# Placement of the hidden-activation high/low split inside the FFN pair join, on the Scalar and Vector engines

A Trainium2 kernel in raw Bass, reviewed for correctness before it was run.

## The reference

~~~python
import math
import jax, jax.numpy as jnp
from jax import lax
import numpy as np
D_MODEL = 1024
BATCH = 1
SEQ = 512
DEPTH = 4
DEC_BATCH = 8
DEC_SEQ = 1
PAST_LEN = 256
PAGE_SIZE = 128
N_MIXERS = 3
POOL_WINDOWS = (2, 4, 8, 16)
N_POOL_GROUPS = len(POOL_WINDOWS)
POOL_GROUP = D_MODEL // N_POOL_GROUPS
POOL_HIST = max(POOL_WINDOWS) - 1
CONV_WIDTH = 31
CONV_HIST = CONV_WIDTH - 1
N_HEADS = 8
HEAD_DIM = D_MODEL // N_HEADS
QK_DIM = HEAD_DIM // 2
D_FF = -(-8 * D_MODEL // (3 * 256)) * 256
QBLOCK = 128
NORM_EPS = 1e-6
MASK_VALUE = -1e30
N_POOL_LAYERS = len(range(0, DEPTH, N_MIXERS))
N_CONV_LAYERS = len(range(1, DEPTH, N_MIXERS))
N_ATTN_LAYERS = len(range(2, DEPTH, N_MIXERS))
kernel_name = "pool_conv_diffattn_hybrid_step"
def rmsnorm(x, g):
    xf = x.astype(jnp.float32)
    y = xf * lax.rsqrt(jnp.mean(xf * xf, axis=-1, keepdims=True) + NORM_EPS)
    return (y * g.astype(jnp.float32)).astype(x.dtype)
def layernorm(x, g, b):
    xf = x.astype(jnp.float32)
    mu = jnp.mean(xf, axis=-1, keepdims=True)
    xc = xf - mu
    y = xc * lax.rsqrt(jnp.mean(xc * xc, axis=-1, keepdims=True) + NORM_EPS)
    return (y * g.astype(jnp.float32) + b.astype(jnp.float32)).astype(x.dtype)
def alibi_slopes():
    return jnp.exp2(-8.0 * jnp.arange(1, N_HEADS + 1, dtype=jnp.float32) / N_HEADS)
def pool_mix(u, n_hist, w, scale):
    B, L, D = u.shape
    T = L - n_hist
    uf = u.astype(jnp.float32)
    cs = jnp.concatenate([jnp.zeros((B, 1, D), jnp.float32), jnp.cumsum(uf, axis=1)], axis=1)
    hi = np.arange(n_hist + 1, L + 1)
    diffs = []
    for g, win in enumerate(POOL_WINDOWS):
        lo = np.maximum(hi - win, 0)
        cnt = (hi - lo).astype(np.float32)
        sl = slice(g * POOL_GROUP, (g + 1) * POOL_GROUP)
        mean = (cs[:, hi, sl] - cs[:, lo, sl]) / cnt[None, :, None]
        diffs.append(mean - uf[:, n_hist:, sl])
    d = jnp.stack(diffs, axis=2)
    y = jnp.einsum('btgc,gcd->btgd', d, w.astype(jnp.float32)).reshape(B, T, D)
    return (y * scale.astype(jnp.float32)).astype(u.dtype)
def conv_module(h, hist, w_in, b_in, dw, dw_b, ln_g, ln_b, w_out, b_out):
    a = h @ w_in + b_in
    glu = a[..., :D_MODEL] * jax.nn.sigmoid(a[..., D_MODEL:])
    full = jnp.concatenate([hist, glu], axis=1)
    c = lax.conv_general_dilated(full, dw[:, None, :], window_strides=(1,), padding='VALID',
                                 dimension_numbers=('NWC', 'WIO', 'NWC'),
                                 feature_group_count=D_MODEL) + dw_b
    c = jax.nn.silu(layernorm(c, ln_g, ln_b))
    y = c @ w_out + b_out
    return y, full[:, -CONV_HIST:]
def swiglu(h, w_gate, w_up, w_down):
    return (jax.nn.silu(h @ w_gate) * (h @ w_up)) @ w_down
def diff_project(h, w_qkv, q_norm, k_norm):
    B, T, _ = h.shape
    q, k, v = jnp.split(h @ w_qkv, 3, axis=-1)
    q = rmsnorm(q.reshape(B, T, N_HEADS, 2, QK_DIM), q_norm)
    k = rmsnorm(k.reshape(B, T, N_HEADS, 2, QK_DIM), k_norm)
    v = v.reshape(B, T, N_HEADS, HEAD_DIM)
    return q, k, v
def diff_core(q, k, v, q_pos, k_pos, lam):
    s = jnp.einsum('bqhcd,bkhcd->bhcqk', q, k).astype(jnp.float32) * (QK_DIM ** -0.5)
    dist = (q_pos[:, None] - k_pos[None, :]).astype(jnp.float32)
    s = s - alibi_slopes()[None, :, None, None, None] * dist
    s = jnp.where(dist >= 0, s, MASK_VALUE)
    p = jax.nn.softmax(s, axis=-1)
    a = p[:, :, 0] - lam * p[:, :, 1]
    return jnp.einsum('bhqk,bkhd->bqhd', a.astype(v.dtype), v)
def diff_output(o, subln, w_o, lambda_init):
    B, T = o.shape[:2]
    o = rmsnorm(o, subln) * (1.0 - lambda_init)
    return o.reshape(B, T, D_MODEL) @ w_o
def setup_inputs(seed: int = 0) -> dict:
    key = jax.random.key(seed)
    ks = iter(jax.random.split(key, 40))
    f32 = jnp.float32
    def nrm(shape, scale):
        return jax.random.normal(next(ks), shape, f32) * scale
    n_pages = PAST_LEN // PAGE_SIZE
    n_used = DEC_BATCH * n_pages
    n_phys = n_used + n_used // 4
    perm = jax.random.permutation(next(ks), n_phys)
    page_table = perm[:n_used].reshape(DEC_BATCH, n_pages).astype(jnp.int32)
    return {
        "x_prompt": nrm((BATCH, SEQ, D_MODEL), 1.0),
        "x_sample": nrm((DEC_BATCH, DEC_SEQ, D_MODEL), 1.0),
        "state_pool": nrm((N_POOL_LAYERS, DEC_BATCH, POOL_HIST, D_MODEL), 1.0),
        "state_conv": nrm((N_CONV_LAYERS, DEC_BATCH, CONV_HIST, D_MODEL), 0.5),
        "cache_k": nrm((N_ATTN_LAYERS, n_phys, PAGE_SIZE, N_HEADS, 2, QK_DIM), 1.0),
        "cache_v": nrm((N_ATTN_LAYERS, n_phys, PAGE_SIZE, N_HEADS, HEAD_DIM), 1.0),
        "page_table": page_table,
        "norm_mix": 1.0 + nrm((DEPTH, D_MODEL), 0.05),
        "norm_ffn": 1.0 + nrm((DEPTH, D_MODEL), 0.05),
        "pool_w": nrm((N_POOL_LAYERS, N_POOL_GROUPS, POOL_GROUP, POOL_GROUP), POOL_GROUP ** -0.5),
        "pool_scale": 1.0 + nrm((N_POOL_LAYERS, D_MODEL), 0.1),
        "conv_w_in": nrm((N_CONV_LAYERS, D_MODEL, 2 * D_MODEL), D_MODEL ** -0.5),
        "conv_b_in": nrm((N_CONV_LAYERS, 2 * D_MODEL), 0.01),
        "conv_dw": nrm((N_CONV_LAYERS, CONV_WIDTH, D_MODEL), CONV_WIDTH ** -0.5),
        "conv_dw_b": nrm((N_CONV_LAYERS, D_MODEL), 0.01),
        "conv_ln_g": 1.0 + nrm((N_CONV_LAYERS, D_MODEL), 0.05),
        "conv_ln_b": nrm((N_CONV_LAYERS, D_MODEL), 0.01),
        "conv_w_out": nrm((N_CONV_LAYERS, D_MODEL, D_MODEL), D_MODEL ** -0.5),
        "conv_b_out": nrm((N_CONV_LAYERS, D_MODEL), 0.01),
        "attn_w_qkv": nrm((N_ATTN_LAYERS, D_MODEL, 3 * D_MODEL), D_MODEL ** -0.5),
        "attn_q_norm": 1.0 + nrm((N_ATTN_LAYERS, QK_DIM), 0.05),
        "attn_k_norm": 1.0 + nrm((N_ATTN_LAYERS, QK_DIM), 0.05),
        "attn_lq1": nrm((N_ATTN_LAYERS, QK_DIM), 0.1),
        "attn_lk1": nrm((N_ATTN_LAYERS, QK_DIM), 0.1),
        "attn_lq2": nrm((N_ATTN_LAYERS, QK_DIM), 0.1),
        "attn_lk2": nrm((N_ATTN_LAYERS, QK_DIM), 0.1),
        "attn_subln": 1.0 + nrm((N_ATTN_LAYERS, HEAD_DIM), 0.05),
        "attn_w_o": nrm((N_ATTN_LAYERS, D_MODEL, D_MODEL), D_MODEL ** -0.5),
        "ffn_w_gate": nrm((DEPTH, D_MODEL, D_FF), D_MODEL ** -0.5),
        "ffn_w_up": nrm((DEPTH, D_MODEL, D_FF), D_MODEL ** -0.5),
        "ffn_w_down": nrm((DEPTH, D_FF, D_MODEL), D_FF ** -0.5),
    }
def reference(x_prompt, x_sample, state_pool, state_conv, cache_k, cache_v, page_table,
              norm_mix, norm_ffn, pool_w, pool_scale,
              conv_w_in, conv_b_in, conv_dw, conv_dw_b, conv_ln_g, conv_ln_b, conv_w_out, conv_b_out,
              attn_w_qkv, attn_q_norm, attn_k_norm, attn_lq1, attn_lk1, attn_lq2, attn_lk2,
              attn_subln, attn_w_o, ffn_w_gate, ffn_w_up, ffn_w_down):
    xp, xs = x_prompt, x_sample
    Bp, Tp, _ = xp.shape
    Bs, Ts, _ = xs.shape
    past = page_table.shape[1] * PAGE_SIZE
    pool_p, pool_s, conv_p, conv_s = [], [], [], []
    kp_rows, vp_rows, ks_rows, vs_rows = [], [], [], []
    ia = ib = ic = 0
    for i in range(DEPTH):
        kind = i % N_MIXERS
        hp = rmsnorm(xp, norm_mix[i])
        hs = rmsnorm(xs, norm_mix[i])
        if kind == 0:
            yp = pool_mix(hp, 0, pool_w[ia], pool_scale[ia])
            full_s = jnp.concatenate([state_pool[ia], hs], axis=1)
            ys = pool_mix(full_s, POOL_HIST, pool_w[ia], pool_scale[ia])
            pool_p.append(hp[:, -POOL_HIST:])
            pool_s.append(full_s[:, -POOL_HIST:])
            ia += 1
        elif kind == 1:
            cargs = (conv_w_in[ib], conv_b_in[ib], conv_dw[ib], conv_dw_b[ib],
                     conv_ln_g[ib], conv_ln_b[ib], conv_w_out[ib], conv_b_out[ib])
            yp, hist_p = conv_module(hp, jnp.zeros((Bp, CONV_HIST, D_MODEL), hp.dtype), *cargs)
            ys, hist_s = conv_module(hs, state_conv[ib], *cargs)
            conv_p.append(hist_p)
            conv_s.append(hist_s)
            ib += 1
        else:
            lambda_init = 0.8 - 0.6 * math.exp(-0.3 * i)
            lam = (jnp.exp(jnp.sum(attn_lq1[ic].astype(jnp.float32) * attn_lk1[ic].astype(jnp.float32)))
                   - jnp.exp(jnp.sum(attn_lq2[ic].astype(jnp.float32) * attn_lk2[ic].astype(jnp.float32)))
                   + lambda_init)
            q, k, v = diff_project(hp, attn_w_qkv[ic], attn_q_norm[ic], attn_k_norm[ic])
            nb = Tp // QBLOCK
            qb = q.reshape(Bp, nb, QBLOCK, N_HEADS, 2, QK_DIM).transpose(1, 0, 2, 3, 4, 5)
            posb = jnp.arange(Tp).reshape(nb, QBLOCK)
            kpos = jnp.arange(Tp)
            ob = lax.map(lambda a: diff_core(a[0], k, v, a[1], kpos, lam), (qb, posb))
            o = ob.transpose(1, 0, 2, 3, 4).reshape(Bp, Tp, N_HEADS, HEAD_DIM)
            yp = diff_output(o, attn_subln[ic], attn_w_o[ic], lambda_init)
            kp_rows.append(k)
            vp_rows.append(v)
            qn, kn, vn = diff_project(hs, attn_w_qkv[ic], attn_q_norm[ic], attn_k_norm[ic])
            k_past = cache_k[ic][page_table].reshape(Bs, past, N_HEADS, 2, QK_DIM)
            v_past = cache_v[ic][page_table].reshape(Bs, past, N_HEADS, HEAD_DIM)
            k_all = jnp.concatenate([k_past, kn.astype(k_past.dtype)], axis=1)
            v_all = jnp.concatenate([v_past, vn.astype(v_past.dtype)], axis=1)
            os_ = diff_core(qn, k_all, v_all, past + jnp.arange(Ts), jnp.arange(past + Ts), lam)
            ys = diff_output(os_, attn_subln[ic], attn_w_o[ic], lambda_init)
            ks_rows.append(kn)
            vs_rows.append(vn)
            ic += 1
        xp = xp + yp
        xs = xs + ys
        xp = xp + swiglu(rmsnorm(xp, norm_ffn[i]), ffn_w_gate[i], ffn_w_up[i], ffn_w_down[i])
        xs = xs + swiglu(rmsnorm(xs, norm_ffn[i]), ffn_w_gate[i], ffn_w_up[i], ffn_w_down[i])
    return (xp, xs, jnp.stack(pool_p), jnp.stack(pool_s), jnp.stack(conv_p), jnp.stack(conv_s),
            jnp.stack(kp_rows), jnp.stack(vp_rows), jnp.stack(ks_rows), jnp.stack(vs_rows))
_drawn_inputs = setup_inputs
def setup_inputs(seed=0):
    import zlib
    import numpy as np
    out = dict(_drawn_inputs(seed))
    spreads = {}
    factors = {'conv_b_in': 5.381,
     'conv_dw_b': 5.619,
     'conv_ln_b': 8.0,
     'conv_b_out': 6.76,
     'attn_q_norm': 3.366,
     'attn_lq1': 4.852,
     'attn_lk1': 200.0,
     'attn_lq2': 61.032,
     'attn_lk2': 64.0,
     'attn_subln': 3.813}
    for name, (base, spread) in spreads.items():
        noise = np.random.default_rng([zlib.crc32(name.encode()), seed]).standard_normal(out[name].shape)
        drawn = base * np.exp(spread * noise) if base else spread * noise
        out[name] = __import__('jax').numpy.asarray(drawn.astype(out[name].dtype))
    for name, factor in factors.items():
        out[name] = (out[name] * factor).astype(out[name].dtype)
    return out
~~~

## The kernel before

This version passed the check below.

Parts that the change does not touch are left out, as marked.

~~~python
import math
from contextlib import ExitStack
import numpy as np
import concourse.bass as bass
from concourse import mybir
F32 = mybir.dt.float32
F32R = mybir.dt.float32r
I32 = mybir.dt.int32
ALU = mybir.AluOpType
ACT = mybir.ActivationFunctionType
AX = mybir.AxisListType
P = 128
D = 1024
KT = D // P
SEQ, DEC = 512, 8
T = SEQ + DEC
HALF = T // 2
FF = 2816
FT = FF // P
HEADS, QK = 8, 64
PAST, PAGE = 256, 128
WINDOWS = (2, 4, 8, 16)
HIST_P, HIST_C, TAPS = 15, 30, 31
EPS = 1e-6
LAMBDA_INIT = 0.8 - 0.6 * math.exp(-0.3 * 2)
SCALE = QK ** -0.5
TAIL_P = HIST_P + DEC
TAIL_C = HIST_C + DEC
FH = 11
PLAIN = 4
PAIRS_OF = (range(0, FH - PLAIN), range(FH - PLAIN, 2 * FH - PLAIN))
PAIRS = 2 * FH - PLAIN
LOADS, DOWN, DOWN_M = [], [], []
_u, _m = 2 * PLAIN, 2 * PLAIN
LOADS += [("unit", n, n) for n in range(_u)]
for _pairs in PAIRS_OF:
    LOADS += [("pair", _j, g) for _j in _pairs for g in range(2)]
    DOWN.append(_u)
# ... lines 39 to 41 left out
FFN_UNITS, FFN_TILES = _u, _m
UNIT_LOAD = {at_[1]: l for l, at_ in enumerate(LOADS) if at_[0] == "unit"}
PAIR_LOAD = {at_[1]: l for l, at_ in enumerate(LOADS) if at_[0] == "pair" and at_[2] == 0}
ORDER = [("pool0", 2, 8), ("ffn0", FFN_UNITS, FFN_TILES), ("conv_in", 16, 16), ("conv_out", 8, 8),
         ("ffn1", FFN_UNITS, FFN_TILES), ("qkv", 24, 24), ("w_o", 8, 8),
         ("ffn2", FFN_UNITS, FFN_TILES), ("pool1", 2, 8), ("ffn3", FFN_UNITS, FFN_TILES)]
UNIT, TILE = {}, {}
# ... lines 49 to 52 left out
UNITS = _u
V_MIX, V_FFN, V_PSCALE, V_BIN, V_DWB, V_LNG, V_LNB, V_BOUT, V_DW, V_QN, V_KN, V_SUB = (
    0, 32, 64, 80, 96, 104, 112, 120, 128, 376, 377, 378)
C_ID, C_BLK, C_DIST, C_POS, C_SEL, C_HALF, C_DIAG = 0, 128, 256, 768, 1024, 1056, 1058
N_CONST = C_DIAG + 32
BAND = P + max(WINDOWS)
B_MAIN, B_EDGE, B_HIST, B_SMP, B_OWN = 0, 4 * BAND, 4 * BAND + 64, 4 * BAND + 96, 4 * BAND + 104
N_BAND = B_OWN + KT
SS, ROOT, RSTD = 0, 5, 10
def sample_row(b, h=0):
    return 32 * (b % 4) + HEADS * (b // 4) + h
KEY_BANKS = DEC * HEADS // 2
TURN_BANK = (0, 1, 2, 0, 1, 2, 3, 1)
# ... lines 66 to 96 left out
XIN = {1: 0, 2: 1, 3: 2, 4: 3, 5: 4, 7: 5}
PIECES = (((0, 0), (P, 1)), ((0, 2),), ((0, 3),))
MIX = {"pool0": 0, "conv": 9, "attn": 17, "pool1": 26}
VEC_LOADS = (8, 7)
DVE_TILES, POOL_TILES, PE_TILES = (1, 3), (0, 2), (4, 5, 6, 7)
SHIFTS, ROUNDS = 4, 8
ZW = SEQ + SHIFTS * (ROUNDS - 1)
TAPS_IN_LOOP = (0, 4, 10, 17, 23, 30, 46, 62)
PRODUCTS_IN_LOOP = (4, 12, 20, 28, 36, 44, 56, 62)
BY_SP = 8
DIAGONALS_AT = (1, 6, 11, 20)
STORED = {"pool0": 2, "conv": 4, "attn": 4 + 2 * HEADS, "pool1": 6 + 2 * HEADS, "end": 4 + 2 * HEADS + 2 * KT}
# ... lines 109 to 135 left out
def trunk_step(nc, x_prompt, x_sample, state_pool, state_conv, cache_k, cache_v, page_table,
# ... lines 137 to 143 left out
    with ctx:
# ... lines 145 to 251 left out
        POOL_IN = ((x_rows, xs_rows, hist_rows, band_c, stage), (x_turned, xs_l, hist_l, band_l, rows_l))
# ... lines 253 to 307 left out
        R = P
# ... lines 309 to 330 left out
        acc = nc.alloc_psum_tensor("acc", [P, 4, 512], F32)
        pair = nc.alloc_psum_tensor("pair", [P, 2, 512], F32)
        bank6 = nc.alloc_psum_tensor("bank6", [P, 512], F32)
        bank7 = nc.alloc_psum_tensor("bank7", [P, 512], F32)
        bank = [bank6, bank7]
        def sem(name):
            return ctx.enter_context(nc.semaphore(name))
# ... lines 338 to 390 left out
        XS = ((xn0, xn0_hi, xn0_lo, slice(0, 4)), (xn0, xn0_hi, xn0_lo, slice(4, 8)), (xt, xt_hi, xt_lo, 1),
              (xt, xt_hi, xt_lo, 0), (xt, xt_hi, xt_lo, 2))
        XS = [(own[:, k], hi[:, k], lo[:, k]) for own, hi, lo, k in XS]
        XS += [(xn1[:, 4:8], late_hi[:, 1], late_lo[:, 1]), (xt3[:], late_hi[:, 0], late_lo[:, 0])]
        X_SUMMED = (0, 0, 2, 1, 4, 0, 3)
        X_READ = (1, 3, 3, 2, 4, 0, 3)
        BLOCK_W = [(t[:, 0, :], t[:, 1, :]) for t in (block0, block1, block2)]
        BLOCK_W += [(w_hi[b // 2][:, b % 2 * 512:b % 2 * 512 + 512], w_lo[b // 2][:, b % 2 * 512:b % 2 * 512 + 512]) for b in range(4)]
        EARLY_W = [(t[:, 0, :], t[:, 1, :]) for t in early]
        W_SUM = (None, None, 1, 0, 2, 3, None)
# ... lines 401 to 419 left out
        TP = {"start": 0, "conv": 12, "pool1": 18, "end": 34}
# ... lines 421 to 546 left out
        def _(pe):
# ... lines 548 to 705 left out
            def ffn(layer):
# ... lines 707 to 721 left out
                def seven_blocks(j, tiles_done):
                    J = PAIRS * layer + j
# ... lines 724 to 751 left out
                for half in range(2):
                    for j in PAIRS_OF[half]:
                        seven_blocks(j, m0 + DOWN_M[half])
                    if half and layer >= 2:
# ... lines 756 to 1089 left out
        def _(act):
# ... lines 1091 to 1168 left out
                    split(At(0))
                    take_tile(6, 4, bank6[:])
                act.wait_ge(smp_ready, q + 1)
                act.activation(mix_hi[:, :, SEQ:T], smp_diff[:], ACT.Copy).then_inc(mix_hi_ok, 1)
                high(2)
                high(3)
                if q == 0:
                    split(At(1))
                next_tile(0)
                next_tile(1)
                high(4)
                high(5)
                if q == 0:
                    take_tile(7, 5, bank7[:])
                next_tile(2)
                next_tile(3)
                high(6)
                high(7)
                if q == 0:
                    take_tile(8, 6, bank6[:])
                    take_tile(9, 7, bank7[:])
                    take_batch(10, vec[:, P:2 * P], bank6[:, 0:P])
                    take_batch(11, vec[:, 2 * P:379], bank7[:, 0:123])
                next_tile(4)
                next_tile(5)
                high_next(6)
                high_next(7)
                squares(r, At(6), 6)
                split(At(u + 3))
                squares(r, At(7), 7)
            def take_tile(n, k, src):
                take_batch(n, x[:, k, 0:SEQ], src)
            def ffn(layer):
                u, m0, r = UNIT[f"ffn{layer}"], TILE[f"ffn{layer}"], 2 * layer + 1
                token_scale(r)
                if layer == 0:
                    act.wait_ge(lam_sums, 2)
                    act.activation(lam_tmp[:, QK:QK + 2], lam_tmp[:, QK:QK + 2], ACT.Exp).then_inc(lam_exps, 1)
                if layer == 2:
                    act.wait_ge(stored, 16 * STORED["attn"])
                if layer % 3 == 0:
                    act.wait_ge(state_ready, 2 * (layer // 3) + 2)
                def x_high(b):
                    act.wait_ge(x_scaled, layer + 1)
                    if X_SUMMED[b]:
                        act.wait_ge(x_summed, 4 * layer + X_SUMMED[b])
                    own, hi, _ = XS[b]
                    act.activation(hi, own, ACT.Copy).then_inc(xs_hi_ok, 1)
                def high(j, b):
                    q, J = raw_of_pair(layer, j), PAIRS * layer + j
                    if b < 2:
                        act.wait_ge(landed[q.slot(4)], (q.turn(4).v + 1) * 16)
                    elif b == 6:
                        act.wait_ge(landed[(q + 1).slot(4)], ((q + 1).turn(4).v + 1) * 16)
                    else:
                        act.wait_ge(w_summed, 4 * J + (3, 1, 2, 4)[b - 2])
                    act.activation(block_w(j, b)[0], block_of(b, q), ACT.Copy).then_inc(blk_hi, 1)
                def h_high(f):
                    act.wait_ge(h_ready, FT * layer + f + 1)
                    act.activation(h_hi[:, f % FH, :], h2[:], ACT.Copy).then_inc(h_hi_ok, 1)
                def copy_begun(J, b):
                    act.wait_ge(blk_done, 7 * J + b + 1)
                    if J:
                        act.wait_ge(joined, 4 * J - 3 + b // 2)
                    if J == PAIRS * layer and b == 0:
                        act.wait_ge(sg_ready, FT * layer + PLAIN)
                    act.activation(begun[b // 2][:], pair[:, J % 2, 0:HALF], ACT.Copy).then_inc(begun_ok, 1)
                for c in range(PLAIN):
                    n, f = At(u + 2 * c), FT * layer + c
                    if c + 1 < PLAIN:
                        split(n + 2)
                    else:
                        for b in range(3):
                            high(0, b)
                    act.wait_ge(evacuated, m0 + 2 * c + 1)
                    act.activation(silu2[:], gate_n[:], ACT.Silu).then_inc(sg_ready, 1)
                    if c + 2 == PLAIN:
                        x_high(1)
                        x_high(2)
                    if c + 1 < PLAIN:
                        split(n + 3)
                    else:
                        for b in (3, 4):
                            high(0, b)
                        x_high(4)
                        act.wait_ge(units_done, u + 2 * PLAIN)
                        x_high(5)
                        copy_begun(PAIRS * layer, 0)
                        high(0, 5)
                        x_high(6)
                        high(0, 6)
                    if c + 1 < PLAIN:
                        h_high(c)
                    if c + 3 == PLAIN:
                        x_high(0)
                    if c + 2 == PLAIN:
                        x_high(3)
                def join(j, ahead, last):
                    J, f = PAIRS * layer + j, PLAIN + j
                    for b in range(7):
                        if b == 6:
                            if j == 0:
                                copy_begun(J + 1, 0)
                            act.wait_ge(joined, 4 * J + 4)
                            act.activation(silu2[:, HALF:T], silu2[:, HALF:T], ACT.Silu).then_inc(sg_ready, 1)
                        if b in (0, 2, 4) and (b or j > 1):
                            copy_begun(J, b)
                        else:
                            act.wait_ge(blk_done, 7 * J + b + 1)
                        if b == 4:
                            if j == 0:
                                ahead(2)
                                ahead(3)
                            act.wait_ge(joined, 4 * J + 1)
                            act.activation(silu2[:, 0:HALF], silu2[:, 0:HALF], ACT.Silu)
                        if b == (0 if j else 2) and j != PAIRS_OF[1][0]:
                            h_high(f - 1)
                        if j or b not in (2, 3):
                            ahead(b)
                    if last:
                        h_high(f)
                gain = {0: V_MIX + 8, 1: V_MIX + 16, 2: None, 3: None}[layer]
                def down_first():
                    for c in range(KT):
                        n = At(u + DOWN[0] + 2 * c)
                        if c + 1 < KT:
                            split(n + 2, 768)
                            split(n + 3, 640)
                        else:
                            j = PAIRS_OF[1][0]
                            for b in range(3):
                                high(j, b)
                            act.wait_ge(units_done, n.start + 1)
                            for b in (3, 4):
                                high(j, b)
                            act.wait_ge(units_done, n.start + 2)
                            for b in (5, 6):
                                high(j, b)
                def down(i):
                    for c in range(4):
                        n, m = at(u + DOWN[1] + 2 * c, 8, i), at(c, 4, i)
                        last = i != 0 and c == 3 if layer >= 2 else False
                        if n.i is not None or n.start + 2 < UNITS:
                            split(n + 2, 1024 if layer < 2 and c == 3 or last else 768)
                        if layer >= 2 and i + c:
                            take_turned(layer, m.start - 1)
                        if layer == 2 and m.start == KT - 1:
                            updated(r + 1, m0 + DOWN_M[1], m, c, gain)
                        if n.i is not None or n.start + 3 < UNITS:
                            split(n + 3, 1024 if layer < 2 and c == 3 or last else 640)
                        if layer < 2 or layer == 2 and m.start < KT - 1:
                            updated(r + 1, m0 + DOWN_M[1], m, c, gain)
                for half in range(2):
                    for j in PAIRS_OF[half]:
                        last = j == PAIRS_OF[half][-1]
                        def ahead(b):
                            if not last:
                                high(j + 1, b)
                            elif b in (4, 6):
                                split(At(u + DOWN[half] + b // 2 - 2), (768, 640)[b // 2 - 2])
                        join(j, ahead, last)
                    if half == 0:
                        down_first()
                    elif layer < 2:
                        with act.Fori(0, 2) as i:
                            down(i)
                    else:
                        if layer == 2:
                            act.wait_ge(h_lo_ok, 3 * FT)
                        for i in range(2):
                            down(i)
                        if layer == 3:
                            take_turned(layer, KT - 1)
            def take_turned(layer, m):
                tb = TP["pool1" if layer == 2 else "end"] + 2 * m
                cols = slice(m * P, (m + 1) * P)
                if layer == 2:
                    take_batch(tb, x_turned[:, :, cols], bank6[:, :].rearrange("p (b c) -> p b c", b=4))
                    take_batch(tb + 1, xs_l[:, cols], bank7[0:DEC, 0:P])
                else:
                    take_batch(tb, y_sb[:, m, 0:SEQ], bank6[:, :])
                    take_batch(tb + 1, y_sb[0:DEC, m, SEQ:SEQ + P], bank7[0:DEC, 0:P])
            def conv_mixer():
                u, m0 = UNIT["conv_in"], TILE["conv_in"]
                token_scale(2)
                def tap(w, i):
                    return vec[:, V_DW + w * KT + i:V_DW + w * KT + i + 1]
                def products(f0, f1):
                    for f in range(f0, min(f1, TAPS * len(POOL_TILES))):
                        t, w = divmod(f, TAPS)
                        i = POOL_TILES[t]
                        if w == 0:
                            act.wait_ge(glu_ready, i + 1)
                            act.activation(conv[:, i, 0:SEQ], glu[:, i, 0:SEQ], ACT.Identity, scale=tap(0, i),
                                           bias=vec[:, V_DWB + i:V_DWB + i + 1]).then_inc(prod_ready, 1)
                        else:
                            p = (TAPS - 1) * t + w - 1
                            if p >= 3:
                                act.wait_ge(prod_added, p - 2)
                            act.activation(prod_p[:, p % 3, :], glu[:, i, w:w + SEQ], ACT.Copy, scale=tap(w, i)).then_inc(prod_ready, 1)
                def take_sum(j, summed):
                    k = PE_TILES[j]
                    act.wait_ge(tile_stacked, j + 1)
                    act.activation(conv[:, k, 0:SEQ], summed[:], ACT.Identity,
                                   bias=vec[:, V_DWB + k:V_DWB + k + 1]).then_inc(conv_pe_ready, 1)
                for i in range(KT):
                    n = At(u + 2 * i)
                    split(n + 2)
                    if i:
                        products(PRODUCTS_IN_LOOP[i - 1], (PRODUCTS_IN_LOOP[i - 1] + PRODUCTS_IN_LOOP[i]) // 2)
                    split(n + 3)
                    if i == 6:
                        take_sum(0, bank6)
                    if i == 7:
                        take_sum(1, bank7)
                    act.wait_ge(evacuated, m0 + 2 * i + 2)
                    if i >= 2:
                        act.wait_ge(glu_ready, i - 1)
                    act.activation(gate_s[:, i % 2, :], act_in[:, 1, :], ACT.Sigmoid,
                                   bias=vec[:, V_BIN + KT + i:V_BIN + KT + i + 1]).then_inc(gate_ready, 1)
                    if i in (1, 2):
                        for b in range(2 * i - 2, 2 * i):
                            take_batch(TP["conv"] + b, hist_c[:, 2 * b:2 * b + 2, :, 0:HIST_C],
                                       bank[b % 2][:, 0:480].rearrange("p (k b j) -> p k b j", k=2, b=DEC))
                    products((PRODUCTS_IN_LOOP[i - 1] + PRODUCTS_IN_LOOP[i]) // 2 if i else 0, PRODUCTS_IN_LOOP[i])
                act.wait_ge(glu_ready, KT)
                act.wait_ge(tile_stacked, 2)
                for f in range(BY_SP, 16):
                    to, src = shift(3, f)
                    act.dma_start(to, src).then_inc(glu_in_act, 16)
                act.wait_ge(stored, 16 * STORED["pool0"])
# ... lines 1400 to 1558 left out
        def _(dve):
# ... lines 1560 to 1684 left out
            def ffn(layer):
# ... lines 1686 to 1689 left out
                if layer % 3 == 0:
                    dve.wait_ge(state_ready, 2 * (layer // 3) + 2)
                def scaled(k):
                    g = vec[:, V_FFN + 8 * layer + k:V_FFN + 8 * layer + k + 1]
                    for h, to in enumerate((xn0, xn1)):
                        cols = slice(h * HALF, (h + 1) * HALF)
                        last = dve.scalar_tensor_tensor(to[:, k, :], x[:, k, cols], g, rstd[:, cols], ALU.mult, ALU.mult)
                    return last
                def x_low(b):
                    dve.wait_ge(xs_hi_ok, 7 * layer + b + 1)
                    if X_READ[b]:
                        dve.wait_ge(x_summed, 4 * layer + X_READ[b])
                    own, hi, lo = XS[b]
                    dve.tensor_tensor(lo, own, hi.bitcast(F32), ALU.subtract).then_inc(xs_lo_ok, 1)
                def w_sum_2(j):
                    q, J = raw_of_pair(layer, j), PAIRS * layer + j
                    gate, up = (raw[:, (q + g).slot(4), :] for g in range(2))
                    for g in range(2):
                        dve.wait_ge(landed[(q + g).slot(4)], ((q + g).turn(4).v + 1) * 16)
                    if J:
                        dve.wait_ge(blk_lo, 7 * J - 2)
                    dve.tensor_tensor(w_sum[:, 0, :], up[:, 0:512], up[:, 512:1024], ALU.add).then_inc(w_summed, 1)
                    dve.tensor_tensor(w_sum[:, 2, :], gate[:, 0:512], up[:, 0:512], ALU.subtract).then_inc(w_summed, 1)
                    dve.wait_ge(w_summed, 4 * J + 1)
                    dve.tensor_tensor(w_sum[:, 1, :], w_sum[:, 0, :], gate[:, 0:512], ALU.subtract).then_inc(w_summed, 1)
                def w_sum_4(j):
                    q, J = raw_of_pair(layer, j), PAIRS * layer + j
                    dve.wait_ge(w_summed, 4 * J + 3)
                    if J:
                        dve.wait_ge(blk_lo, 7 * J - 1)
                    dve.tensor_tensor(w_sum[:, 3, :], raw[:, q.slot(4), 512:1024], w_sum[:, 1, :], ALU.subtract).then_inc(w_summed, 1)
                def low(j, b):
                    dve.wait_ge(blk_hi, 7 * (PAIRS * layer + j) + b + 1)
                    hi, lo = block_w(j, b)
                    dve.tensor_tensor(lo, block_of(b, raw_of_pair(layer, j)), hi.bitcast(F32), ALU.subtract).then_inc(blk_lo, 1)
                def h_low(f):
                    dve.wait_ge(h_hi_ok, FT * layer + f + 1)
                    dve.tensor_tensor(h_lo[:, f % FH, :], h2[:], h_hi[:, f % FH, :].bitcast(F32), ALU.subtract).then_inc(h_lo_ok, 1)
                for c in range(PLAIN):
                    n, f = At(u + 2 * c), FT * layer + c
                    if c + 1 == PLAIN:
                        w_sum_2(0)
                        w_sum_4(0)
                    dve.wait_ge(units_done, n.start + 1)
                    if c:
                        dve.wait_ge(sg_ready, f)
                    dve.tensor_tensor(halves(gate_n[:]), accumulator(At(0)), halves(rstd[:]), ALU.mult).then_inc(evacuated, 1)
                    if c + 1 < PLAIN:
                        split(n + 2)
                    else:
                        for b in range(4):
                            low(0, b)
                    if c == 0:
                        for k in range(4):
                            scaled(k)
                    if c + 2 == PLAIN:
                        x_low(1)
                        x_low(2)
                    if c == 1:
                        dve.wait_ge(x_scaled, layer + 1)
                        dve.wait_ge(stored, 16 * STORED[("pool0", "conv", "attn", "pool1")[layer]])
                        for to, a, b, made in ((xt[:, 0], xn1[:, 0:4], xn0[:, 0:4], 0), (xt[:, 1], xn1[:, 4:8], xt[:, 0], 1),
                                         (xt3[:], xn0[:, 4:8], xt[:, 1], 2), (xt[:, 2], xn1[:, 4:8], xn1[:, 0:4], 0)):
                            if made:
                                dve.wait_ge(x_summed, 4 * layer + made)
                            dve.tensor_tensor(to, a, b, ALU.subtract).then_inc(x_summed, 1)
                    dve.wait_ge(units_done, n.start + 2)
                    dve.tensor_tensor(halves(up2[:]), accumulator(At(1)), halves(rstd[:]), ALU.mult).then_inc(evacuated, 1)
                    if c + 1 == PLAIN:
                        low(0, 4)
                        x_low(4)
                        for b in (5, 6):
                            x_low(b)
                            low(0, b)
                    dve.wait_ge(sg_ready, f + 1)
                    dve.wait_ge(evacuated, m0 + 2 * c + 2)
                    dve.tensor_tensor(h2[:], up2[:], silu2[:], ALU.mult).then_inc(h_ready, 1)
                    if c + 1 < PLAIN:
                        split(n + 3)
                        h_low(c)
                    else:
                        w_sum_2(1)
                    if c == 0:
                        for k in range(4, KT):
                            last = scaled(k)
                        last.then_inc(x_scaled, 1)
                    if c + 3 == PLAIN:
                        x_low(0)
                    if c + 2 == PLAIN:
                        x_low(3)
                def join(j, ahead, last):
                    J, f = PAIRS * layer + j, PLAIN + j
                    gate_0, only_t1, gate_1 = (block_bank(J, b) for b in (1, 3, 5))
                    for b in range(7):
                        dve.wait_ge(blk_done, 7 * J + b + 1)
                        if b == 1:
                            dve.wait_ge(begun_ok, 3 * J + 1)
                            dve.tensor_tensor(silu2[:, 0:HALF], gate_0, begun[0][:], ALU.add).then_inc(joined, 1)
                        if b == 3:
                            dve.wait_ge(begun_ok, 3 * J + 2)
                            dve.tensor_tensor(with_t1[:], only_t1, begun[1][:], ALU.add).then_inc(joined, 1)
                        if b == 4:
                            dve.wait_ge(begun_ok, 3 * J + 3)
                            dve.tensor_tensor(up_1, only_t1, begun[2][:], ALU.add).then_inc(joined, 1)
                        if b == 5:
                            dve.wait_ge(joined, 4 * J + 2)
                            dve.tensor_tensor(silu2[:, HALF:T], gate_1, with_t1[:], ALU.add).then_inc(joined, 1)
                        if b == 6:
                            dve.wait_ge(sg_ready, FT * layer + f + 1)
                            dve.wait_ge(joined, 4 * J + 3)
                            dve.tensor_tensor(h2[:, HALF:T], up_1, silu2[:, HALF:T], ALU.mult)
                            dve.tensor_tensor(h2[:, 0:HALF], block_bank(J, 6), silu2[:, 0:HALF], ALU.mult).then_inc(h_ready, 1)
                        ahead(b)
                        if not last and b == (0 if j else 3):
                            w_sum_4(j + 1)
                        if b == (0 if j else 2) and j != PAIRS_OF[1][0]:
                            h_low(f - 1)
                        if b == 5 and j + 2 <= PAIRS_OF[j >= PAIRS_OF[1][0]][-1]:
                            w_sum_2(j + 2)
                    if last:
                        h_low(f)
                gain = {0: V_MIX + 8, 1: V_MIX + 16, 2: None, 3: None}[layer]
                def down_first():
                    for c in range(KT):
                        n = At(u + DOWN[0] + 2 * c)
                        j = PAIRS_OF[1][0]
                        if c + 1 < KT:
                            split(n + 2, 768)
                        else:
                            w_sum_2(j)
                            w_sum_4(j)
                            for b in range(5):
                                low(j, b)
                        dve.wait_ge(units_done, n.start + 2)
                        dve.tensor_tensor(halves(x[:, c, :]), accumulator(At(c)), halves(x[:, c, :]), ALU.add).then_inc(evacuated, 1)
                        if c + 1 < KT:
                            split(n + 3, 640)
                        else:
                            for b in (5, 6):
                                low(j, b)
                            w_sum_2(j + 1)
                def down(i):
                    for c in range(4):
                        n, m = at(u + DOWN[1] + 2 * c, 8, i), at(c, 4, i)
                        last = i != 0 and c == 3 if layer >= 2 else False
                        if n.i is not None or n.start + 2 < UNITS:
                            split(n + 2, 1024 if layer < 2 and c == 3 or last else 768)
                        dve.wait_ge(units_done, (n + 2).v)
                        out = tile_of(x, m) if layer < 3 else x_out[:, c, :]
                        dve.tensor_tensor(halves(out), accumulator(At(c)), halves(tile_of(x, m)), ALU.add)\
                           .then_inc(evacuated, 1)
                        if n.i is not None or n.start + 3 < UNITS:
                            if layer == 2 and n.i is None and m.start == KT - 1:
                                dve.wait_ge(sq_ready, 48)
                                dve.wait_ge(sq_added, 47)
                                dve.tensor_tensor(sqacc[:], sqacc[:], sq[:, 1, :], ALU.add).then_inc(sq_added, 1)
                            split(n + 3, 1024 if layer < 2 and c == 3 or last else 640)
                        if gain is not None:
                            next_low(XIN[r + 1], m, gain)
                for half in range(2):
                    for j in PAIRS_OF[half]:
                        last = j == PAIRS_OF[half][-1]
                        def ahead(b):
                            if not last:
                                low(j + 1, b)
                            elif b in (4, 6):
                                split(At(u + DOWN[half] + b // 2 - 2), (768, 640)[b // 2 - 2])
                        join(j, ahead, last)
                    if half == 0:
                        if layer == 0:
                            lambdas()
                        down_first()
                    elif layer < 2:
                        with dve.Fori(0, 2) as i:
                            down(i)
                    else:
                        for i in range(2):
                            down(i)
            def conv_mixer():
                u, m0 = UNIT["conv_in"], TILE["conv_in"]
                dve.wait_ge(rstd_ready, 3)
                step(dve.memset(glu[:, :, 0:HIST_C], 0.0))
                n = SHIFTS * KT * (ROUNDS - 1)
                by_shift = taps_t[:].rearrange("p s r i -> p r s i")
                step(dve.tensor_copy(by_shift[:, 0:ROUNDS - 1], vec[:, V_DW:V_DW + n].rearrange(
                    "p (r s i) -> p r s i", r=ROUNDS - 1, s=SHIFTS)[:, :, :, PE_TILES[0]:KT]))
                step(dve.memset(by_shift[:, ROUNDS - 1], 0.0))
                dve.tensor_copy(by_shift[:, ROUNDS - 1, 0:SHIFTS - 1], vec[:, V_DW + n:V_DW + TAPS * KT].rearrange(
                    "p (s i) -> p s i", s=SHIFTS - 1)[:, :, PE_TILES[0]:KT]).then_inc(taps_ready, 1)
                def taps(f0, f1):
                    for f in range(f0, f1):
                        t, w = divmod(f, TAPS)
                        i = DVE_TILES[t]
                        tap = vec[:, V_DW + w * KT + i:V_DW + w * KT + i + 1]
                        tap_sum = pair[:, t % 2, :]
                        out = conv[:, i, 0:SEQ] if w == TAPS - 1 else tap_sum
                        if w == 0:
                            ins = dve.tensor_scalar(out, glu[:, i, 0:SEQ], tap, vec[:, V_DWB + i:V_DWB + i + 1], ALU.mult, ALU.add)
                        else:
                            ins = dve.scalar_tensor_tensor(out, glu[:, i, w:w + SEQ], tap, tap_sum, ALU.mult, ALU.add)
                        if w < TAPS - 1:
                            step(ins)
                        else:
                            ins.then_inc(conv_dve_ready, 1)
                for i in range(KT):
                    n = At(u + 2 * i)
                    dve.wait_ge(units_done, (n + 1).v)
                    if i:
                        dve.wait_ge(glu_ready, i)
                    dve.tensor_tensor(halves(act_in[:, 0, :]), accumulator(At(0)), halves(rstd[:]), ALU.mult).then_inc(evacuated, 1)
                    split(n + 2)
                    if i >= 2:
                        taps(TAPS_IN_LOOP[i - 1], (TAPS_IN_LOOP[i - 1] + TAPS_IN_LOOP[i]) // 2)
                    dve.wait_ge(units_done, (n + 2).v)
                    dve.tensor_tensor(halves(act_in[:, 1, :]), accumulator(At(1)), halves(rstd[:]), ALU.mult).then_inc(evacuated, 1)
                    split(n + 3)
                    dve.wait_ge(gate_ready, i + 1)
                    dve.wait_ge(evacuated, m0 + 2 * i + 1)
                    dve.scalar_tensor_tensor(glu[:, i, HIST_C:HIST_C + T], act_in[:, 0, :], vec[:, V_BIN + i:V_BIN + i + 1],
                                             gate_s[:, i % 2, :], ALU.add, ALU.mult).then_inc(glu_ready, 1)
                    if i >= 1:
                        if i == 1:
                            dve.wait_ge(glu_ready, i + 1)
                        taps((TAPS_IN_LOOP[i - 1] + TAPS_IN_LOOP[i]) // 2 if i >= 2 else 0, TAPS_IN_LOOP[i])
                dve.wait_ge(prod_added, TAPS - 1)
                dve.wait_ge(conv_dve_ready, 2)
                dve.tensor_tensor(sq[:, 1, 0:SEQ], conv[:, 0, 0:SEQ], conv[:, 1, 0:SEQ], ALU.add).then_inc(conv_summed, 1)
                dve.wait_ge(conv_summed, 1)
                dve.tensor_tensor(sq[:, 1, 0:SEQ], sq[:, 1, 0:SEQ], conv[:, 3, 0:SEQ], ALU.add).then_inc(conv_summed, 1)
                dve.wait_ge(glu_ready, KT)
                dve.wait_ge(tp_taken, TP["conv"] + 4)
# ... lines 1921 to 2288 left out
OUTPUTS = (("y_prompt", (1, SEQ, D)), ("y_sample", (DEC, 1, D)),
# ... lines 2290 to 2293 left out
INPUTS = ("x_prompt", "x_sample", "state_pool", "state_conv", "cache_k", "cache_v", "page_table",
# ... lines 2295 to 2298 left out
def kernel(**inputs):
# ... lines 2300 to 2303 left out
    for name in INPUTS:
        a = np.ascontiguousarray(inputs[name])
        arrays[f"in_{name}"] = a
        args.append(nc.dram_tensor(f"in_{name}", a.shape, mybir.dt.from_np(a.dtype), kind="ExternalInput").ap())
    arrays["in_shape_constants"] = constants()
    args.append(nc.dram_tensor("in_shape_constants", (P, N_CONST + N_BAND), F32, kind="ExternalInput").ap())
    for name, shape in OUTPUTS:
        args.append(nc.dram_tensor(f"out_{name}", shape, F32, kind="ExternalOutput").ap())
# ... lines 2312 to 2315 left out
~~~

## The change

In the seven-block join of the feed-forward layers, the previous hidden tile `h2` is split into a high part (`h_high`, ScalarE) and a low part (`h_low`, VectorE). The change puts that split at block 2 for every pair that has it, where it already stood for pair 0. At block 0 both engines can then prepare the next pair's weight block and start the gate sum without first waiting for `h2` of the pair before. The number and order of the splits, and the slots they fill, stay the same.

~~~diff
--- before.py
+++ after.py
@@ -1280,9 +1280,9 @@
                                 ahead(2)
                                 ahead(3)
                             act.wait_ge(joined, 4 * J + 1)
                             act.activation(silu2[:, 0:HALF], silu2[:, 0:HALF], ACT.Silu)
-                        if b == (0 if j else 2) and j != PAIRS_OF[1][0]:
+                        if b == 2 and j != PAIRS_OF[1][0]:
                             h_high(f - 1)
                         if j or b not in (2, 3):
                             ahead(b)
                     if last:
@@ -1801,9 +1801,9 @@
                             dve.tensor_tensor(h2[:, 0:HALF], block_bank(J, 6), silu2[:, 0:HALF], ALU.mult).then_inc(h_ready, 1)
                         ahead(b)
                         if not last and b == (0 if j else 3):
                             w_sum_4(j + 1)
-                        if b == (0 if j else 2) and j != PAIRS_OF[1][0]:
+                        if b == 2 and j != PAIRS_OF[1][0]:
                             h_low(f - 1)
                         if b == 5 and j + 2 <= PAIRS_OF[j >= PAIRS_OF[1][0]][-1]:
                             w_sum_2(j + 2)
                     if last:
~~~

## The check

The check is the build for the chip, then a run in the instruction-level simulator with its race detector on. The run must end, and the outputs must be finite and agree with the reference within bounds. The ways it can end:

A. it passes
B. a data race: two accesses to the same memory (SBUF, PSUM or DRAM) that nothing orders, a PSUM bank conflict among them
C. a semaphore race: a wait that different increments can meet, or an increment or clear that is not ordered with a wait and can change what the wait sees
D. deadlock or hang: instructions wait on each other for ever, whether the build finds the cycle, the simulator stops, or the run times out
E. NaN or inf turns up in an output or on the way
F. wrong values: finite, but they differ from the reference by more than the check allows
G. a read of memory that was never written or still holds another tile's data, or an access out of bounds
H. the build refuses the kernel: no space, an operand or instruction that the hardware rules do not allow, or a check of the builder such as low-precision accumulation
I. the chip stops the program with an error

## The review, before the run

**Counts.** Each `f` still gets exactly one `h_high` and one `h_low`, in the same order. `j == PAIRS_OF[1][0]` (7) is still skipped, and `if last` still handles f = 10 and f = 21. The totals of `h_hi_ok` and `h_lo_ok` are unchanged, so the visible `act.wait_ge(h_lo_ok, 3 * FT)` holds. The down products get the same totals.

**Deadlock.** ScalarE at b = 2 waits for `blk_done` 7J+3, `joined` 4J-2 and `h_ready` FT·layer+f. The last two come from VectorE's join of J-1. VectorE at b = 2 waits for `blk_hi` 7(J+1)+3 and then `h_hi_ok`. ScalarE produces both without needing anything later from VectorE. At b = 0 and 1, `high(j+1, 0)` and `high(j+1, 1)` need only `landed`. Pair 0 already ran in this arrangement. No cycle found.

**`h2`.** It is written at b = 6. Its readers are `h_high`, which `h_hi_ok` orders before `h_low`, and `h_low` itself. The next write waits for `joined` 4J+3, which VectorE increments at b = 4, after `h_low`. Safe.

**`begun`.** `copy_begun` waits for `joined` 4J-3+b//2, which is the exact read of the turn before. Safe.

**`with_t1`.** The write at b = 3 waits for `begun_ok` 3J+2. ScalarE reaches that copy only after `wait_ge(joined, 4 * J + 4)` of J-1, so the read at b = 5 of J-1 is covered. Safe.

**`up_1`.** It is read at b = 6 of J-1 and written at b = 4 of J. `h_low` at b = 2 still lies between, and it waits through `h_hi_ok` and `h_ready`. Safe.

**`silu2[:, HALF:T]`.** It is written at b = 5, after `h_low` and `joined` 4J+2. Safe.

**`silu2[:, 0:HALF]`: least trusted.** VectorE reads it in the last multiply of b = 6 of J-1, `h2[:, 0:HALF] = block_bank(J, 6) * silu2[:, 0:HALF]`, which increments `h_ready`. VectorE writes it at b = 1 of J with `tensor_tensor(silu2[:, 0:HALF], gate_0, begun[0][:], ALU.add)`.

Before the change, b = 0 of J held `h_low(f - 1)`. Its `h_hi_ok` wait follows ScalarE's `h_ready` wait, so the read was known to be finished. `blk_hi` of `high(j+1, 0)` also came after that `h_ready` wait. Both links are now gone.

Beside the `blk_done` 7J+1 wait of b = 0, which the `blk_done` 7J+2 wait below includes, the waits VectorE still makes between the read and the write, for j ≥ 1 other than 7, are these:
- `low(j, 6)` needs `blk_hi` 7J+7. ScalarE produces it after `joined` 4(J-1)+4 (b = 5) and `landed`, with no `h_ready`.
- `low(j+1, 0)` needs `blk_hi` 7J+8, which at b = 0 now follows only `blk_done`, `landed` and, for j > 1, `joined` 4J-3.
- `w_sum_4(j+1)` needs `w_summed` 4(J+1)+3 and `blk_lo` 7J+6. VectorE raised both at b = 5 of J-1, before the read.
- `blk_done` 7J+2 needs the low parts of blocks 0 and 1 of J, made during b = 0 and 1 of J-1. At the pair 0 to pair 1 step, ScalarE waits for block 0 of J+1 before it issues `sg_ready` for J. So that block cannot depend on this `h_ready`.
- `begun_ok` 3J+1 needs `joined` 4J-3 and `blk_done` 7J+1.

None of these follows the read, so only program order on one engine is left. The kernel does not treat that as enough for a write after a read. `X_READ` makes VectorE wait on its own `x_summed` before `x_low`. `w_sum_2` waits on VectorE's own `blk_lo`. `conv_mixer` has `if i: dve.wait_ge(glu_ready, i)` before it rewrites `act_in[:, 0, :]`. The Trainium skill's VectorE page likewise says that the gap between Vector instructions is no data-visibility fence.

Pair 0 is covered although its split was already at b = 2. `w_sum_2(1)` follows the plain `h2` product and waits for `w_summed` 4J+1, which VectorE increments after that product. Pair 7 has the whole of `down_first` before it. The first exposed place is pair 1 of layer 0.

**Other.** Shapes, indices, dtypes and numerics are unchanged. Values in an in-order simulation would stay right. The remaining doubt is a hidden PE wait on `h_ready` before block 1, or a detector that accepts same-engine write-after-read.

Chances: A 17%, B 75%, C 2%, D 3%, E 0%, F 1%, G 1%, H 1%, I 0%.

Forecast: B.

## The result

The version failed with a data race.

~~~text
RaceCondition: Single-core race (core 0)
WRITE(silu2_99) without proper synchronization with prior op READ(silu2_99) which is DVE instruction #128, but this WRITE is only synchronized with DVE instructions through #126.
Prior Instruction I-22994 : DVE TensorTensor out=[dt.float32@h2_102_set:[[520, 128], [1, 260]]] in=[dt.float32@pair_set:[[1024, 128], [1, 260]], dt.float32@silu2_99_set:[[520, 128], [1, 260]]] op=AluOpType.mult  update:S[h_ready]++1
Current Instruction I-23005 : DVE TensorTensor wait:S[begun_ok]>=4 out=[dt.float32@silu2_99_set:[[520, 128], [1, 260]]] in=[dt.float32@bank6_set:[[512, 128], [1, 260]], dt.float32@begun0_95_set:[[260, 128], [1, 260]]] op=AluOpType.add  update:S[joined]++1
~~~

## The repair

A later version passed the same check. Against the failing version:

~~~diff
--- before.py
+++ after.py
@@ -1778,18 +1778,19 @@
                     if c + 2 == PLAIN:
                         x_low(3)
                 def join(j, ahead, last):
                     J, f = PAIRS * layer + j, PLAIN + j
                     gate_0, only_t1, gate_1 = (block_bank(J, b) for b in (1, 3, 5))
                     for b in range(7):
                         dve.wait_ge(blk_done, 7 * J + b + 1)
                         if b == 1:
                             dve.wait_ge(begun_ok, 3 * J + 1)
+                            dve.wait_ge(h_ready, FT * layer + f)
                             dve.tensor_tensor(silu2[:, 0:HALF], gate_0, begun[0][:], ALU.add).then_inc(joined, 1)
                         if b == 3:
                             dve.wait_ge(begun_ok, 3 * J + 2)
                             dve.tensor_tensor(with_t1[:], only_t1, begun[1][:], ALU.add).then_inc(joined, 1)
                         if b == 4:
                             dve.wait_ge(begun_ok, 3 * J + 3)
                             dve.tensor_tensor(up_1, only_t1, begun[2][:], ALU.add).then_inc(joined, 1)
                         if b == 5:
                             dve.wait_ge(joined, 4 * J + 2)
~~~

## Why

The race is on `silu2[:, 0:HALF]`, between two VectorE instructions in consecutive pairs of the join. The reader is the last multiply at b = 6 of one pair: `dve.tensor_tensor(h2[:, 0:HALF], block_bank(J, 6), silu2[:, 0:HALF], ALU.mult).then_inc(h_ready, 1)`. The writer is the gate sum at b = 1 of the next pair: `dve.tensor_tensor(silu2[:, 0:HALF], gate_0, begun[0][:], ALU.add).then_inc(joined, 1)`.

The message fixes the trip. The writer carries `wait:S[begun_ok]>=4`. The code waits for `3 * J + 1`, so J = 1: pair 1 of layer 0, with pair 0's multiply as the reader.

The instruction names agree. After that multiply VectorE issues:
- `low(1, 6)`, two instructions with its wait;
- the `blk_done` wait of b = 0;
- `low(2, 0)`, two;
- `w_sum_4(2)`, three;
- the `blk_done` wait of b = 1, the `begun_ok` wait, and the add.

That makes eleven, and I-22994 plus 11 is I-23005.

Before the change, b = 0 of pair 1 also held `h_low(f - 1)`. With f = 5 it waits for `h_hi_ok` 5. ScalarE raises that only after `h_high` has waited for `h_ready` 5: four plain tiles plus pair 0's multiply. So the read was known to have finished before the add at b = 1. The changed condition `if b == 2 and j != PAIRS_OF[1][0]:` moves `h_high` to b = 2 on ScalarE and `h_low` behind the add on VectorE. On ScalarE, `high(2, 0)` also no longer follows the `h_ready` wait, so `low(2, 0)` gives no cover either.

Of the waits that remain, the one traced here to the latest VectorE instruction is in `w_sum_4(2)`, which waits for `w_summed` 4·2 + 3 = 11. That count comes from the last subtraction of `w_sum_2(2)`, at b = 5 of pair 0. If waits are not numbered, the next two VectorE instructions after it are the two `h2` multiplies. This fits "only synchronized with DVE instructions through #126" against a read at #128. The match of #126 to that subtraction is an inference from code order; the tool does not name it.

The repair is one line, `dve.wait_ge(h_ready, FT * layer + f)`; every other line of its hunk is context. In the code shown, `h_ready` is raised only by VectorE, once per hidden tile. When pair j begins, the count due is `FT * layer + PLAIN + j`, which is `FT * layer + f`. At pair 1 of layer 0 that is 5, reached by the very multiply that reads `silu2[:, 0:HALF]`. The instruction that raises it lies earlier in VectorE's own program, so the wait cannot block itself. It holds for every pair, including the last pair of each half.

This is a true ordering, since the wait is met only on completion of the read. It does not hide the access from the detector. The split stays at b = 2, so the weight block prepared at b = 0 still does not wait for `h2`; the VectorE gate sum at b = 1 again waits for the `h2` product of the pair before, so that part of the aim is given up. The repaired version differs from the failing one by this line alone and passed, so nothing else in the change failed the check.

The run stopped at the first race. Whether later pairs would also have been reported, and whether the failing version's values would have been right, is not run. Moving the split on only one of the two engines is not run either.

## On a chip

Nothing shown establishes harm on a chip. The Trainium skill's VectorE page measures stale reads only where a read follows a write with no semaphore, and says one intervening Vector instruction removed them; here a write follows a read, with three Vector computations between by the code. The added wait is still an explicit guarantee, before the add, that the read has completed.

## The review in hindsight

The forecast was right, and so was the place. The deciding step was asking which VectorE waits still follow the `silu2[:, 0:HALF]` read once `h_low` has left b = 0, and working each one back to the increment that meets it. The step "VectorE raised both at b = 5 of J-1, before the read" fits the reported limit of #126.

It also found from the kernel's own code, such as `if i: dve.wait_ge(glu_ready, i)`, that program order on one engine was not treated as enough. It named pair 1 of layer 0, which `begun_ok` >= 4 confirms.

One small flaw: the list of remaining waits is given for every j ≥ 1 other than 7, but `low(j+1, 0)` and `w_sum_4(j+1)` do not run for the last pair of a half. There even fewer waits remain, so the conclusion stands.

## What to carry to other kernels

When an instruction that waits is moved later, list every buffer its wait was protecting, not only the one it reads: here a wait placed for `h2` also ordered the reuse of `silu2`. For each reuse between the old and the new place, work every remaining wait back to its increment and see whether that increment is ordered after the completion of the last access. Include reuse on a single engine such as VectorE, where this check does not take program order between compute instructions as synchronisation. If a link is lost, one candidate is a wait on the count that the last reader itself raises; check that no other increment can meet that wait and that every other earlier access is ordered too.
